# A change to a kernel

A Trainium2 kernel in raw Bass. Each change is traced through the code before it is run; then its result is given, and at the end why.

## The inputs

From the reference program:

~~~python
D_MODEL = 1024
BATCH = 1
SEQ = 1024
DEPTH = 2
GRID_W = 64
CTX_LEN = 256
ROPE_BASE = 10000.0
A_HEADS = 4
A_DQK = D_MODEL // (8 * A_HEADS)
A_DV = 2 * A_DQK
A_WIDTH = A_HEADS * A_DV
A_QK = A_HEADS * 2 * A_DQK
Q_BLOCK = 128
B_HEADS = 4
B_DK = D_MODEL // (4 * B_HEADS)
B_DV = D_MODEL // (4 * B_HEADS)
B_WIDTH = B_HEADS * B_DV
B_QK = B_HEADS * B_DK
RET_CHUNK = 128
RET_LOG_GAMMA = tuple(math.log(1.0 - 2.0 ** (-5 - h)) for h in range(B_HEADS))
C_GROUPS = 4
C_WIDTH = D_MODEL // 4
C_GW = C_WIDTH // C_GROUPS
POOL_WINDOWS = (2, 4, 8, 16)
D_WIDTH = D_MODEL // 4
CONV_K = 31
MIX_WIDTH = A_WIDTH + B_WIDTH + C_WIDTH + D_WIDTH
D_FF = ((8 * D_MODEL + 3 * 256 - 1) // (3 * 256)) * 256
COL_SIZES = (A_QK, A_WIDTH, B_QK, B_WIDTH, A_QK, B_QK, B_WIDTH, B_WIDTH, C_WIDTH, 2 * D_WIDTH)
CTX_COLS = A_QK + A_WIDTH + B_QK + B_WIDTH
IN_COLS = sum(COL_SIZES)
kernel_name = 'hybrid_diffusion_parallel_groups'
_drawn_inputs = setup_inputs
def setup_inputs(seed: int = 0) -> dict:
    key = jax.random.key(seed)
    ks = jax.random.split(key, 28)
    L, D = DEPTH, D_MODEL
    def nrm(k, shape, s):
        return jax.random.normal(k, shape, jnp.float32) * s
    def gain(k, shape):
        return 1.0 + 0.1 * jax.random.normal(k, shape, jnp.float32)
    return {
        'x': nrm(ks[0], (BATCH, SEQ, D), 1.0),
        'c': nrm(ks[1], (BATCH, D), 1.0),
        'ctx': nrm(ks[2], (BATCH, CTX_LEN, D), 1.0),
        'c_ctx': nrm(ks[3], (D,), 1.0),
        'w_ada': nrm(ks[4], (L, D, 6 * D), 0.5 * D ** -0.5),
        'b_ada': nrm(ks[5], (L, 6 * D), 0.02),
        'g_pre_mix': gain(ks[6], (L, D)),
        'g_post_mix': gain(ks[7], (L, D)),
        'g_pre_ffn': gain(ks[8], (L, D)),
        'g_post_ffn': gain(ks[9], (L, D)),
        'w_in': nrm(ks[10], (L, D, IN_COLS), D ** -0.5),
        'w_out': nrm(ks[11], (L, MIX_WIDTH, D), MIX_WIDTH ** -0.5),
        'lam_q1': nrm(ks[12], (L, A_DQK), 0.1),
        'lam_k1': nrm(ks[13], (L, A_DQK), 0.1),
        'lam_q2': nrm(ks[14], (L, A_DQK), 0.1),
        'lam_k2': nrm(ks[15], (L, A_DQK), 0.1),
        'g_subln': gain(ks[16], (L, A_DV)),
        'w_pool': nrm(ks[17], (L, C_GROUPS, C_GW, C_GW), C_GW ** -0.5),
        's_pool': 0.5 + 0.1 * jax.random.normal(ks[18], (L, C_WIDTH), jnp.float32),
        'conv_w': nrm(ks[19], (L, CONV_K, 1, D_WIDTH), CONV_K ** -0.5),
        'conv_b': nrm(ks[20], (L, D_WIDTH), 0.02),
        'conv_ln_g': gain(ks[21], (L, D_WIDTH)),
        'conv_ln_b': nrm(ks[22], (L, D_WIDTH), 0.02),
        'w_conv_out': nrm(ks[23], (L, D_WIDTH, D_WIDTH), D_WIDTH ** -0.5),
        'w_ffn_gate': nrm(ks[24], (L, D, D_FF), D ** -0.5),
        'w_ffn_up': nrm(ks[25], (L, D, D_FF), D ** -0.5),
        'w_ffn_down': nrm(ks[26], (L, D_FF, D), D_FF ** -0.5),
    }
def setup_inputs(seed=0):
    import zlib
    import numpy as np
    out = dict(_drawn_inputs(seed))
    spreads = {}
    factors = {'lam_q1': 26.857,
     'lam_k1': 5.361,
     'lam_q2': 8.0,
     'lam_k2': 200.0,
     'conv_b': 8.0,
     'conv_ln_g': 2.724,
     'conv_ln_b': 35.899,
     'g_subln': 3.816,
     's_pool': 3.522}
    for name, (base, spread) in spreads.items():
        noise = np.random.default_rng([zlib.crc32(name.encode()), seed]).standard_normal(out[name].shape)
        drawn = base * np.exp(spread * noise) if base else spread * noise
        out[name] = jnp.asarray(drawn.astype(out[name].dtype))
    for name, factor in factors.items():
        out[name] = (out[name] * factor).astype(out[name].dtype)
    return out
~~~

## The kernel

This version passes the check below. Parts that the changes do not touch are left out, as marked.

~~~python
import math
from contextlib import ExitStack
import numpy as np
import concourse.bass as bass
from concourse import mybir
ALU = mybir.AluOpType
ACT = mybir.ActivationFunctionType
AX = mybir.AxisListType
F32 = mybir.dt.float32
F16 = mybir.dt.float16
P = 128
D = 1024
KD = D // P
LAYERS = 2
CTX, LAT = 256, 1024
TOK = CTX + LAT
# ... lines 17 to 22 left out
HA, DQ, DV = 4, 32, 64
HB, DK = 4, 64
TAPS, HALF = 31, 15
PADW = HALF + CTX + HALF + LAT + HALF
# ... lines 27 to 29 left out
H, U, G, Y = 0, 8, 16, 24
# ... lines 31 to 50 left out
        last = l == LAYERS - 1
        for first in (1, 3):
# ... lines 53 to 79 left out
def build(nc, a, out):
    with ExitStack() as ctx:
        def sb(name, shape, dt=F32):
            return ctx.enter_context(nc.sbuf_tensor(name, shape, dt))
        def sem(name):
            return ctx.enter_context(nc.semaphore(name))
        R = sb("R", [P, 32, TOK])
        X = sb("X", [P, 4 * PADW])
        stage = sb("stage", [P, 2, KD, P])
        whi = sb("whi", [P, 2, KD, P], F16)
        wlo = sb("wlo", [P, 2, KD, P], F16)
        ident = sb("ident", [P, P])
        ones = sb("ones", [P, P])
        perm = sb("perm", [P, P])
        SW = sb("SW", [P, 768])
# ... lines 95 to 104 stand in the diff
        epsv = tiny[:, 1:3]
        smax = tiny[:, 4:8].rearrange("p (b c) -> p b c", b=2)
        nbias = tiny[:, 8:12].rearrange("p (b c) -> p b c", b=2)
        den = tiny[:, 12:16].rearrange("p (b c) -> p b c", b=2)
        beta = tiny[:, 24:26]
        st8 = sb("st8", [P, 4, 8])
        rl, rinv = st8[:, 3, 0:4], st8[:, 3, 4:8]
        PS = ctx.enter_context(nc.psum_tensor("PS", [P, 8, 512], F32))
        R16 = R[:, :, :].rearrange("p r t -> p (r t)").bitcast(F16).rearrange("p (r t) -> p r t", r=32)
        PSF = PS[:, :, :].rearrange("p b t -> p (b t)")
# ... lines 115 to 134 left out
        def xrow(i):
            return X[:, i * PADW:i * PADW + TOK]
# ... lines 137 to 151 left out
        vw_fwd = SW[:, 0:512]
        KV_BANKS = ((7, 4), (5, 2))
        P1 = [R[:, U + i, :] for i in range(2)]
        P2 = [R[:, U + 2 + i, :] for i in range(2)]
        Wt = [R[:, U + 4 + i, :] for i in range(2)]
# ... lines 157 to 162 stand in the diff
        wend = rtab[:, 8:16]
        g128 = rtab[:, 16:18]
        PER_LAYER = dict(
# ... lines 166 to 169 left out
            state_fwd=NTILE - 1,
            sc_ps=NTILE, masked=NTILE, y_ps=NTILE, y_mid=NTILE, y_sq=NTILE, y_var=NTILE, y_pow=NTILE, y_norm=NTILE,
            yt_ps=NTILE, yb_sum=NTILE, yb_hi=NTILE, yb_done=NTILE,
# ... lines 173 to 179 stand in the diff
        ada_landed = [sem(f"ada_landed{i}") for i in range(KD)]
        w_landed = [sem(f"w_landed{j}") for j in range(2)]
        ffn_ring_landed = [sem(f"ffn_ring_landed{j}") for j in range(2)]
        ring_landed = [sem(f"ring_landed{j}") for j in range(3)]
        for l in range(LAYERS):
            for run in (("c", "l") if l < LAYERS - 1 else ("l",)):
                for n in "scores nbias exps w wt_ps wt pv pv_out".split():
                    S[f"{n}_{run}{l}"] = sem(f"{n}_{run}_{l}")
# ... lines 188 to 210 left out
        def unit0(l, stage, part=0, half=0):
            at = l * LAYER_UNITS
            for name, q, h, n, _ in stages():
                if (name, q, h) == (stage, part, half):
                    return at
                at += n
# ... lines 217 to 222 left out
        UK = gemm_list()
# ... lines 224 to 262 left out
        def turned(p, w):
            return PS[:, 6, 0:w] if p < 2 else PSF[:, 1536 + TOK:1536 + TOK + w]
        def WTb(h, p):
            return wtb[3] if p == 0 and h % 2 else wtb[p]
# ... lines 267 to 282 stand in the diff
                body(i, i, 0)
            if n > 2 * start + 2:
                with eng.Fori(start, n // 2 - 1) as r:
# ... lines 286 to 290 left out
        def _(sp):
            sp.dma_start(small[:, :, :], a["small"]).then_inc(S["smalls"], 16)
            sp.dma_start(csil[:, :, :], a["c2"]).then_inc(S["smalls"], 16)
            sp.dma_start(T[:, 0:256], a["lam"]).then_inc(S["smalls"], 16)
            sp.dma_start(bada[:, 0:ADA_FIRST], a["b_ada"][:, 0:ADA_FIRST]).then_inc(S["b_ada"], 16)
            sp.dma_start(ones[:, :], a["ones"]).then_inc(S["smalls"], 16)
            for name, dst in (("ident", ident), ("rtab", rtab)):
                sp.dma_start(dst[:, :], a[name]).then_inc(S["consts"], 16)
            for i in range(ADA_FIRST):
                if i >= KD:
                    sp.wait_ge(S["ada_used"], i - KD + 1)
                sp.dma_start(R[:, G + i, 0:1024].rearrange("p (k m) -> p k m", k=KD), a["w_ada"][i]
                             ).then_inc(ada_landed[i % KD], 16)
            def modulation(i, j):
                sp.wait_ge(S["ada_used"], i + (ADA_F0 - 1))
                sp.dma_start(ffn_ring[j].rearrange("p (k m) -> p k m", k=KD),
                             a["w_ada"][bass.ds(i + ADA_F0, 1)].rearrange("a p k m -> p (a k) m")
                             ).then_inc(ffn_ring_landed[j], 16)
            def stream(u0, n, K, src, then=None):
                start = 0
                if u0 == 0:
                    for j in range(2):
                        sp.dma_start(stage[:, j, 0:K, :], src[j]).then_inc(w_landed[j], 16)
# ... lines 314 to 316 left out
                with sp.Fori(start, n // 2) as r:
                    for j in range(2):
                        sp.wait_ge(S["w_lo"], 2 * r + (u0 + j - 1))
                        sp.dma_start(stage[:, j, 0:K, :], src[bass.ds(2 * r + j, 1)].rearrange("a p k m -> p (a k) m")
                                     ).then_inc(w_landed[j], 16)
                        if then:
                            then(r, j)
# ... lines 324 to 330 stand in the diff
                for j in range(2):
                    sp.dma_start(R[:, Y + j, :], a["cnt"][j]).then_inc(S["cd_tab"], 16)
                sp.dma_start(SW[:, :], a["swb"][l]).then_inc(S["cd_tab"], 16)
                sp.dma_start(perm[:, :], a["permB"]).then_inc(S["cd_tab"], 16)
                sp.wait_ge(S["u_done"], rows_before(4 * l + 2, 0))
                for j in range(2):
                    sp.dma_start(xrow(2 + j), a["ropeB"][j]).then_inc(S["b_tab"], 16)
# ... lines 338 to 342 left out
                for j in range(2):
                    sp.dma_start(xrow(2 + j), a["ropeA"][j]).then_inc(S["a_tab"], 16)
                sp.dma_start(SW[:, 0:704], a["stk"]).then_inc(S["a_tab"], 16)
# ... lines 346 to 349 left out
                sp.wait_ge(S["vec_ready"], 2 * l + 1)
                n_ada = ADA_PER[l] * (LAT // P)
                sp.dma_start(bada[:, 0:n_ada], a["b_ada"][:, ada0(l):ada0(l) + n_ada]).then_inc(S["b_ada"], 16)
                with sp.Fori(0, LAT // P) as r:
                    for i in range(ADA_PER[l]):
                        j = i % ADA_SLOTS[l]
                        sp.wait_ge(S["ada_used"], ADA_PER[l] * r + (ada0(l) + i - ADA_SLOTS[l] + 1))
# ... lines 357 to 362 left out
                for q, nf in enumerate(FPARTS):
                    gu, down = a["w_gu"][l][2 * f0:2 * (f0 + nf)], a[f"w_down{q}"][l]
                    stream(unit0(l, "gu", q), 2 * nf, KD, gu)
                    if q == 0:
                        stream(unit0(l, "gu", q, 1), 2, KD, gu[0:2])
                        if l == 0:
                            sp.wait_ge(S["u_done"], rows_before(4, 0))
                            sp.wait_ge(S["vec_ready"], 2)
                            sp.dma_start(bada[:, 0:ADA_FFN], a["b_ada"][:, ADA_F0:ADA_F0 + ADA_FFN]).then_inc(S["b_ada"], 16)
# ... lines 372 to 389 left out
        def _(pe):
            mm = nc.tensor.matmul
            def gemm_unit(u, j, K, row0, t0, rows_from=None, t1=TOK, half_of=None):
# ... lines 393 to 410 left out
                last.then_inc(S["units"], 1)
            def gemm(u0, n, K, row0, t0, then=lambda i, j, r: None, rows_from=None, t1=TOK, half_of=None):
                def body(i, j, r):
                    first = isinstance(i, int) and i == 0
# ... lines 415 to 417 left out
            def per_token(k):
# ... lines 419 to 421 left out
                else:
                    pe.wait_ge(S["h_sq_used"], (KD - 1) * (H_STEPS.index(STEPS[k]) + 1))
# ... lines 424 to 426 left out
            def spread(k):
                inst, a0, a1 = STEPS[k]
                pe.wait_ge(S["diag"], k + 1)
                at = spread_to(k)
                for c0, c1 in spans(a0, a1):
                    last = mm(PSF[:, at + c0 - a0:at + c1 - a0], ones[:, :], xrow(1)[:, c0:c1], start=True, stop=True)
                last.then_inc(S["spread"], 1)
            def norm_hook(i, slots, k):
                if i == slots["sum1"]:
                    per_token(k)
                if i == slots["root1"]:
                    spread(k)
                if i == slots["sum2"]:
# ... lines 440 to 459 stand in the diff
                        k1 = min(k0 + 512, keys)
                        last = mm(slot(c)[:, k0:k1], Qst[:, 2 * h + c, bass.ds((t_first + r) * P, P)],
                                  Kst[:, 2 * h + c, k0:k1], start=True, stop=True)
                    last.then_inc(s("scores"), 1)
                def turn(r, h, p):
# ... lines 465 to 468 left out
                    if p == 2:
                        pe.wait_ge(s("exps"), 2 * n + 4 if not (isinstance(r, int) and n == 4 * nt - 1) else 2 * n + 2)
                    elif not (isinstance(r, int) and n == 0 and p == 0):
                        pe.wait_ge(s("wt"), NG * n + p)
# ... lines 473 to 477 left out
                def values(r, h, p):
                    n = 4 * r + h
                    k0, m = groups[p]
                    pe.wait_ge(s("wt"), NG * n + (p + 1))
# ... lines 482 to 485 left out
                    last.then_inc(s("pv"), 1)
                def token_major(r):
                    pe.wait_ge(s("pv_out"), 4 * r + HA)
                    for h in range(HA):
# ... lines 490 to 504 stand in the diff
                        last = nc.tensor.transpose(o_cols[:, j * P:(j + 1) * P],
                                                   AO[:, 2, :, :].rearrange("p h e -> p (h e)")[:, j * P:(j + 1) * P],
                                                   ident[:, :])
                    last.then_inc(S["ot_ps"], 1)
                def tile(r, first=False, last=False):
                    for h in range(HA):
# ... lines 511 to 515 left out
                        if h == 2 and not first:
                            token_major(r - 1)
                        if h == 3 and not first:
                            pe.wait_ge(s("pv_out"), 4 * r + 1)
                            turn_out(r - 1)
# ... lines 521 to 527 stand in the diff
                            pe.wait_ge(S["o_sum"], r + done)
                        if h == 3 and not first:
                            pe.wait_ge(S["ot_done"], r + done)
                        modulation(r, h)
                        if two:
                            for p in range(NG):
                                values(*back(r, h, 2), p)
                scores(0, 0, 0)
                tile(0, first=True)
                if nt > 2:
# ... lines 538 to 543 stand in the diff
                    for p in range(1, NG):
                        turn(nt - 1, h, p)
                    pe.wait_ge(s("pv_out"), 4 * nt - HA + h)
                    for p in range(NG):
                        values(nt - 1, h, p)
                token_major(nt - 1)
# ... lines 550 to 564 stand in the diff
                u0 = unit0(l, "in")
                pe.wait_ge(S["inv"], step_of(4 * l, int(l > 0)) + 1)
                gemm(u0, CD_UNITS, KD, U, t0, rows_from=rows_before(4 * l, int(l > 0)))
# ... lines 568 to 570 left out
                for i in range(6):
                    gemm_unit(u0 + 10 + i, i % 2, KD, U, t0)
                    for m, (row, c0, c1) in rope_turn(l, i):
                        pe.wait_ge(S["slot_free"], u0 + (8 if row < G + 4 else 12))
# ... lines 575 to 719 left out
                for run, t_first, nt, nk in attend_runs(l):
                    attend(l, run, t_first, nt, nk)
                    pe.wait_ge(S["ot_done"], tiles_before(l, run) + nt)
# ... lines 723 to 729 left out
                for q, nf, h, a0, a1, done in ffn_passes(l):
# ... lines 731 to 736 left out
                    with_ada = l == 0 and q == 0
                    gemm(unit0(l, "gu", q, h), n, KD, U, a0,
                         *([ffn_modulation] if with_ada else []), t1=a1, half_of=l,
                         **({} if q else {"rows_from": rows_before(4 * l + 2, 1)}))
                    pe.wait_ge(S["ffn_lo"], at("ffn_lo", l) + done + nf)
# ... lines 742 to 747 stand in the diff
                    for i in range(KD):
                        gemm_unit(unit0(l, "down", q, 1) + i, i % 2, nf, G, y0, None, y1)
                        norm_hook(i, OUT_SLOTS[0] if l < LAYERS - 1 else LAST_SLOTS, step_of(4 * l + 3, 0))
# ... lines 751 to 758 left out
        def _(act):
            A = nc.scalar.activation
            own = Chain(act, S["act_own"])
            def hi_part(v, j, K):
                act.wait_ge(w_landed[j], 8 * v + (16 - 8 * j))
                if not (isinstance(v, int) and v < 2):
                    act.wait_ge(S["units"], v - 1)
                A(whi[:, j, 0:K, :], stage[:, j, 0:K, :], ACT.Copy, scale=WS).then_inc(S["w_hi"], 1)
            def units(u0, n, evac):
                def body(i, j, r):
                    nxt = u0 + i + 1
                    if isinstance(i, int):
                        if nxt < len(UK):
                            hi_part(nxt, 1 - j, UK[nxt])
                    else:
                        hi_part(nxt, 1 - j, UK[u0 + 1])
# ... lines 775 to 780 stand in the diff
                A(xrow(1)[:, a0:a1], PSF[:, spread_to(k):spread_to(k) + a1 - a0], ACT.Copy).then_inc(S["inv"], 1)
            def square_row(d):
                return xrow(2 + d % 2 if d else 0)
            def square_of_h(k, d):
# ... lines 785 to 788 left out
                if d >= 3:
                    act.wait_ge(S["h_sq_used"], base + d - 2)
                A(square_row(d)[:, a0:a1], R[:, H + d, a0:a1], ACT.Square).then_inc(S["h_sq_ready"], 1)
# ... lines 792 to 813 left out
            def attend(l, run, t_first, nt, nk):
                s = lambda n: S[f"{n}_{run}{l}"]
                groups = key_groups(nk)
                NG, keys, done = len(groups), nk * P, tiles_before(l, run)
                def exps(r, h, c):
# ... lines 819 to 822 left out
                    A((P1, P2)[c][h % 2][:, 0:keys], slot(c)[:, 0:keys], ACT.Exp, scale=SCORE,
                      bias=nbias[:, h % 2, c:c + 1], accum_out=den[:, h % 2, c:c + 1]).then_inc(s("exps"), 1)
                def wt_copy(r, h, p):
                    n = 4 * r + h
                    w = groups[p][1] * P
                    act.wait_ge(s("wt_ps"), NG * n + (p + 1))
                    if p or not (isinstance(r, int) and n < 2):
                        if not (isinstance(r, int) and n == 0):
                            act.wait_ge(s("pv"), NG * n + (p + 1 - (NG if p else 2 * NG)))
                    A(WTb(h, p)[:, 0:w], turned(p, w), ACT.Copy).then_inc(s("wt"), 1)
                def pv_copy(r, h):
                    act.wait_ge(s("pv"), NG * (4 * r + h + 1))
                    if not (isinstance(r, int) and r == 0):
                        act.wait_ge(S["o_ps"], r + done)
                    A(headT[:, h, :], pv_head, ACT.Copy).then_inc(s("pv_out"), 1)
                def out_hi(r):
# ... lines 839 to 846 stand in the diff
                            for p in range(1, NG):
                                wt_copy(*back(r, h, 2), p)
                        exps(r, h, 0)
                        if h == 3 and not first:
                            out_hi(r - 1)
                        if h or not first:
                            wt_copy(*back(r, h, 1), 0)
                        exps(r, h, 1)
# ... lines 855 to 860 stand in the diff
                pv_copy(nt - 1, 2)
                for p in range(NG):
                    wt_copy(nt - 1, HA - 1, p)
                pv_copy(nt - 1, 3)
                out_hi(nt - 1)
            for d in range(KD):
                act.dma_start(R[:, H + d, :], a["x"][d]).then_inc(S["h_in"], 16)
            act.wait_ge(S["smalls"], 64)
            A(T[:, 768:784], csil[:, :, :].rearrange("p k s -> p (k s)"), ACT.Tanh, scale=0.5).then_inc(S["c_tanh"], 1)
            act.wait_ge(S["lam_dots"], 1)
            A(lamv[:, 4:8], lamv[:, 0:4], ACT.Exp).then_inc(S["lam_exp"], 1)
            act.wait_ge(S["h_in"], 16 * KD)
            for d in range(KD):
                if d >= 3:
# ... lines 875 to 882 stand in the diff
            for l in range(LAYERS):
                t0 = first_tok(l)
                sp0 = spans(t0)
# ... lines 886 to 888 left out
                for i, (kind, dst) in enumerate(kinds):
                    u = u0 + i
                    hi_part(u + 1, 1 - i % 2, KD)
                    act.wait_ge(S["units"], u + 1)
# ... lines 893 to 911 left out
                for j in range(2):
                    act.wait_ge(S["centered"], at("centered", l) + j + 1)
                    A(xrow(j)[:, t0:], R[:, Y + 6 + j, t0:], ACT.Square).then_inc(S["cd_sq"], 1)
                act.wait_ge(S["var_ps"], at("var_ps", l) + 1)
                A(xrow(2)[:, t0:], slot(1, t0), ACT.Sqrt, scale=1.0 / 256, bias=epsv[:, 1:2]).then_inc(S["ln_root"], 1)
                pool_hi(2, 4)
                for j in range(2):
                    act.wait_ge(S["zed"], at("zed", l) + j + 1)
                    A(xrow(j)[:, t0:], R[:, Y + 6 + j, t0:], ACT.Tanh, scale=0.5).then_inc(S["zed_tanh"], 1)
# ... lines 921 to 961 left out
                for v in range(A_UNITS):
# ... lines 963 to 971 left out
                    for m, (i, c0, c1) in enumerate(rotary(l)):
                        if i == v - 1:
                            act.wait_ge(S["rot"], at("rot", l) + m + 1)
                            A(arow16(i, 2 * c0, c0 + c1), T[:, 512:512 + c1 - c0], ACT.Copy).then_inc(S["rot_hi"], 1)
                for n, (m, i, j, c0, c1) in enumerate(stacks(l)):
                    if n % 2 == 0:
                        act.wait_ge(S["stk_ps"], at("stk_ps", l) + n + 1)
                        A((Kst, Qst)[i // 2][:, 4 * (i % 2) + j, c0:c1], PS[:, STACK_BANKS[n % 4], 0:c1 - c0],
                          ACT.Copy).then_inc(S["stk_act"], 1)
                for t in range(NTILE):
                    act.wait_ge(S["vt_ps"], at("vt_ps", l) + t + 1)
                    A(vtok[:, t, :], PS[:, VALUE_BANKS[t % 4], 0:256], ACT.Copy).then_inc(S["vt_done"], 1)
# ... lines 984 to 988 left out
                def y_square(inst, half, i, src, scale):
# ... lines 990 to 993 left out
                    A(square_row(i)[:, b0:b1], src, ACT.Square, scale=scale).then_inc(S["y_sq_ready"], 1)
                for half, (b0, b1) in enumerate(halves(l)):
                    for i in range(KD):
# ... lines 997 to 1000 left out
                        act.wait_ge(S["units"], u + 1)
                        y_square(4 * l + 1, half, i, slot(i % 2, b0, b1), UNS)
                        A(R[:, U + i, b0:b1], slot(i % 2, b0, b1), ACT.Copy, scale=UNS).then_inc(S["slot_free"], 1)
                for q, nf, h, a0, a1, done in ffn_passes(l):
                    def ffn_evac(i, j, r):
                        if j == 0:
                            act.wait_ge(S["slot_free"], i + (unit0(l, "gu", q, h) - 1))
                            A(xrow(1)[:, a0:a1], slot(0, a0, a1), ACT.Tanh, scale=UNS * 0.5).then_inc(S["g_tanh"], 1)
                        else:
                            act.wait_ge(S["slot_free"], i + (unit0(l, "gu", q, h) + 1))
                            A(hlr(G + r, 1, 0, a0, a1 - a0) if isinstance(r, int) else
                              R16[:, bass.ds(G + r, 1), a0:a1], xrow(3)[:, a0:a1], ACT.Copy).then_inc(S["ffn_hi"], 1)
                    if q == 0 and h == 0:
                        for i in range(2 * nf):
# ... lines 1015 to 1017 left out
                            act.wait_ge(S["units"], u + 1)
                            ffn_evac(i, i % 2, i // 2)
                        continue
# ... lines 1021 to 1029 stand in the diff
                            u = unit0(l, "down", q, half) + i
                            if u + 1 < len(UK):
                                hi_part(u + 1, 1 - i % 2, UK[u + 1])
                            if half:
# ... lines 1034 to 1045 left out
        def _(dve):
            TS, TT, STT = nc.vector.tensor_scalar, nc.vector.tensor_tensor, nc.vector.scalar_tensor_tensor
            RED = nc.vector.tensor_reduce
            own = Chain(dve, S["dve_own"])
            def lo_part(v, j, K):
                dve.wait_ge(S["w_hi"], v + 1)
                STT(wlo[:, j, 0:K, :], stage[:, j, 0:K, :], WS, whi[:, j, 0:K, :],
                    ALU.mult, ALU.subtract).then_inc(S["w_lo"], 1)
            def units(u0, n, evac, wait=True):
                def body(i, j, r):
                    nxt = u0 + i + 1
                    if isinstance(i, int):
                        if nxt < len(UK):
                            lo_part(nxt, 1 - j, UK[nxt])
                    else:
                        lo_part(nxt, 1 - j, UK[u0 + 1])
                    evac(i, j, r)
                pairs(dve, n, body)
            def inverse_root(k):
# ... lines 1065 to 1067 left out
                TS(per_tok[:, 0, 0:n], PS[:, 7, 0:n], 1.0 / D, 1e-6, ALU.mult, ALU.add).then_inc(S["mean_sq"], 1)
# ... lines 1069 to 1125 left out
            def attend(l, run, t_first, nt, nk):
                s = lambda n: S[f"{n}_{run}{l}"]
                groups = key_groups(nk)
                NG, keys, done = len(groups), nk * P, tiles_before(l, run)
# ... lines 1130 to 1137 left out
                def combine(r, h):
# ... lines 1139 to 1144 left out
                    if not (isinstance(r, int) and n < 2):
                        dve.wait_ge(s("wt_ps"), NG * n - NG)
                    STT(Wt[h % 2][:, 0:keys], P2[h % 2][:, 0:keys], beta[:, 0:1], P1[h % 2][:, 0:keys],
                        ALU.mult, ALU.add).then_inc(s("w"), 1)
                    if h == HA - 1:
                        own.link(nc.vector.reciprocal(rinv[:, :], rl[:, :]))
                def out_sum(r):
                    dve.wait_ge(S["o_ps"], r + (done + 1))
                    TT(AO[:, 0, :, :], o_cols.rearrange("p (h e) -> p h e", h=HA),
                       rinv[:, :].rearrange("p (h e) -> p h e", e=1).to_broadcast([P, HA, DV]), ALU.mult).then_inc(S["o_sum"], 1)
# ... lines 1155 to 1157 left out
                    TS(st8[:, 1, 0:4], st8[:, 0, 0:4], 1.0 / DV, 1e-5, ALU.mult, ALU.add).then_inc(S["o_var"], 1)
# ... lines 1159 to 1185 left out
                own.leave(nt - 1, per)
                combine(nt - 1, HA - 1)
                out_sum(nt - 1)
# ... lines 1189 to 1195 stand in the diff
                            bada[:, 0:n].rearrange("p (m s) -> p m s", s=1).to_broadcast([P, n, 2]), ALU.add))
                for b in range(n // KD):
                    l, m = divmod(first // KD + b, 6)
                    norm, kind = divmod(m, 3)
                    src = mod[:, 2 * KD * b:2 * KD * (b + 1)].rearrange("p (d s) -> p s d", s=2)
                    gain = sm(l, "g_post" if kind == 2 else "g_pre", KD * norm, KD).rearrange(
                        "p (s d) -> p s d", s=1).to_broadcast([P, 2, KD])
                    if kind == 0:
                        last = TS(vec[:, l, 1, norm], src, XS, None, ALU.mult)
                    elif kind == 1:
                        own.link(STT(vec[:, l, 0, norm], src, 1.0, gain, ALU.add, ALU.mult))
                        last = TS(vec[:, l, 0, norm], vec[:, l, 0, norm], XS, None, ALU.mult)
                    else:
                        last = TT(vec[:, l, 2, norm], src, gain, ALU.mult)
                last.then_inc(S["vec_ready"], 1)
            dve.wait_ge(S["smalls"], 64)
            lamq = T[:, 0:256].rearrange("p (m x e) -> p m x e", m=4, x=2)
            own.link(TT(T[:, 256:384].rearrange("p (m e) -> p m e", m=4), lamq[:, :, 0, :], lamq[:, :, 1, :], ALU.mult))
            RED(lamv[:, 0:4], T[:, 256:384].rearrange("p (m e) -> p m e", m=4), AX.X, ALU.add).then_inc(S["lam_dots"], 1)
            dve.wait_ge(S["c_tanh"], 1)
            cs = csil[:, :, :].rearrange("p k s -> p (k s)")
            own.link(STT(cs, T[:, 768:784], 1.0, cs, ALU.add, ALU.mult))
            TS(cs, cs, 0.5, None, ALU.mult).then_inc(S["csil"], 1)
            dve.wait_ge(S["lam_exp"], 1)
            dve.wait_ge(S["lam_dots"], 1)
# ... lines 1221 to 1223 left out
            own.link(TT(lamv[:, 14:16], s2[:, :, 0], s2[:, :, 1], ALU.max))
            for l in range(LAYERS):
                own.link(TS(lamv[:, 10 + l:11 + l], lamv[:, 8 + l:9 + l], -1.0, -LAM_INIT[l], ALU.mult, ALU.add))
# ... lines 1227 to 1237 stand in the diff
                sp0 = spans(t0)
                u0 = unit0(l, "in")
                NS = len(segs(l))
# ... lines 1241 to 1248 left out
                def tap(j, n):
                    for x, (p0, c0, w) in enumerate(segs(l)):
                        acc = R[:, Y + 6 + j, c0:c0 + w]
                        wv = small[:, l, bass.ds(SM_AT["conv_w"][0] + j * TAPS + n, 1)]
                        src = Xpad[:, j, bass.ds(p0 - HALF + n, w)]
                        if isinstance(n, int) and n == 0:
                            TS(acc, src, wv, sm(l, "conv_b", j), ALU.mult, ALU.add).then_inc(S["conv"], 1)
                        else:
                            dve.wait_ge(S["conv"], at("conv", l) + j * TAPS * NS + NS * n + (x + 1 - NS))
                            STT(acc, src, wv, acc, ALU.mult, ALU.add).then_inc(S["conv"], 1)
# ... lines 1259 to 1267 left out
                    def f(i, j, r):
                        for x in range(taps):
                            tap(1, taps * i + (first_tap + x))
# ... lines 1271 to 1273 left out
                for i in range(6):
# ... lines 1275 to 1278 left out
                    else:
                        dve.wait_ge(S["gate_tanh"], at("gate_tanh", l) + i - 1)
                        STT(R[:, G + 4 + i, t0:], R[:, G + 4 + i, t0:], 1.0, slot(i % 2, t0),
                            ALU.add, ALU.mult).then_inc(S["slot_free"], 1)
# ... lines 1283 to 1432 left out
                for n, (m, i, j, c0, c1) in enumerate(stacks(l)):
                    if n % 2:
                        dve.wait_ge(S["stk_ps"], at("stk_ps", l) + n + 1)
                        nc.vector.tensor_copy((Kst, Qst)[i // 2][:, 4 * (i % 2) + j, c0:c1],
                                              PS[:, STACK_BANKS[n % 4], 0:c1 - c0]).then_inc(S["stk_dve"], 1)
# ... lines 1438 to 1440 left out
                dve.wait_ge(S["vec_ready"], 2 * l + 2)
# ... lines 1442 to 1450 left out
                for q, nf, h, a0, a1, done in ffn_passes(l):
                    def ffn_evac(i, j, r):
                        if j == 0:
                            dve.wait_ge(S["g_tanh"], at("g_tanh", l) + r + (done + 1))
                            STT(xrow(2)[:, a0:a1], xrow(1)[:, a0:a1], 1.0, slot(0, a0, a1), ALU.add, ALU.mult).then_inc(S["slot_free"], 1)
                        else:
                            dve.wait_ge(S["units"], i + (unit0(l, "gu", q, h) + 1))
                            dve.wait_ge(S["slot_free"], i + unit0(l, "gu", q, h))
                            STT(xrow(3)[:, a0:a1], xrow(2)[:, a0:a1], 2.0 ** -17, slot(1, a0, a1), ALU.mult, ALU.mult).then_inc(S["slot_free"], 1)
                            dve.wait_ge(S["ffn_hi"], at("ffn_hi", l) + r + (done + 1))
                            TT(R16[:, bass.ds(G + r, 1), TOK + a0:TOK + a1], xrow(3)[:, a0:a1].rearrange("p (a t) -> p a t", a=1),
                               R16[:, bass.ds(G + r, 1), a0:a1], ALU.subtract).then_inc(S["ffn_lo"], 1)
# ... lines 1463 to 1469 left out
                    def down_evac(i, j, r):
                        if q:
                            dve.wait_ge(S["units"], i + (unit0(l, "down", q) + 1))
                            row = R[:, bass.ds(Y + i, 1), t0:]
                            STT(row, slot(j, t0).rearrange("p (a t) -> p a t", a=1), UNS, row,
                                ALU.mult, ALU.add).then_inc(S["slot_free"], 1)
                    units(unit0(l, "gu", q, h), 2 * nf, ffn_evac)
                    if q < last_q:
# ... lines 1478 to 1484 stand in the diff
                            u = unit0(l, "down", q, half) + i
                            if u + 1 < len(UK):
                                lo_part(u + 1, 1 - i % 2, UK[u + 1])
                            if half:
                                norm_slot(i, OUT_SLOTS[0] if l < LAYERS - 1 else LAST_SLOTS, k3, Y)
                            dve.wait_ge(S["units"], u + 1)
                            row = R[:, Y + i, b0:b1]
                            STT(row, slot(i % 2, b0, b1), UNS, row, ALU.mult, ALU.add).then_inc(S["slot_free"], 1)
# ... lines 1493 to 1499 left out
        def _(pool):
            TT = nc.gpsimd.tensor_tensor
            own = Chain(pool, S["pool_own"])
            def add_square(k, d):
                inst, a0, a1 = STEPS[k]
                ready, used, n = ("y_sq_ready", "y_sq_used", Y_STEPS.index(STEPS[k])) if inst % 2 else \
                    ("h_sq_ready", "h_sq_used", H_STEPS.index(STEPS[k]))
                if d == 0:
                    return
                pool.wait_ge(S[ready], KD * n + d + 1)
                if d > 1:
                    pool.wait_ge(S[used], (KD - 1) * n + d - 1)
                TT(xrow(0)[:, a0:a1], xrow(0)[:, a0:a1], xrow(2 + d % 2)[:, a0:a1], ALU.add).then_inc(S[used], 1)
# ... lines 1513 to 1517 left out
            def norm_slot(i, slots, k):
                if i == slots["root1"]:
                    root(k)
                if slots["sum2"] >= 0:
                    for d in slots["rows"][i]:
                        add_square(k + 1, d)
                if i == slots["root2"]:
                    root(k + 1)
            pool.memset(nhalf[:, :], -0.5).then_inc(S["small_const"], 1)
# ... lines 1527 to 1535 stand in the diff
                u0 = unit0(l, "in")
                pool.wait_ge(S["u_done"], rows_before(4 * l + 2, 0))
                if l:
# ... lines 1539 to 1547 left out
                for j in range(2):
                    pool.wait_ge(S["slot_free"], u0 + 3 + j)
                    src = Gpad[:, 2 + j, :]
# ... lines 1551 to 1596 left out
def _tables():
# ... lines 1598 to 1600 left out
    def rope(d):
        nf = d // 4
# ... lines 1603 to 1662 left out
    for q, nf in enumerate(FPARTS):
# ... lines 1664 to 1690 left out
~~~

## The check

Each version is built for the chip and then run in the instruction-level simulator with its race detector on. The run must end, and the outputs must be finite and agree with the reference within bounds. A version can fail by a data race, a semaphore race, a deadlock, NaN or inf, wrong values, a read of memory that it has not written, or a refusal by the build. The simulator fills memory that was never written with NaN and refuses most reads of bytes that still belong to an earlier tile.

## Change 1, to the kernel above

~~~diff
--- before.py
+++ after.py
@@ -95,10 +95,10 @@
         T = sb("T", [P, 1024])
         small = sb("small", [P, LAYERS, SM_W])
         vec = sb("vec", [P, LAYERS, 3, 2, 2, KD])
-        csil = sb("csil", [P, KD, 2])
+        cpad = sb("cpad", [P, 2 * KD + 32])
         bada = sb("bada", [P, 48])
         per_tok = sb("per_tok", [P, 2, NTILE])
-        tiny = sb("tiny", [P, 44 + DV])
+        tiny = sb("tiny", [P, 46 + DV])
         lamv = tiny[:, 8:24]
         rtab = tiny[:, 26:44]
         nhalf = tiny[:, 0:1]
@@ -157,6 +157,9 @@
         wtb = [R[:, row, c0:c0 + w] for row, c0, w in ((U + 6, 0, 512), (U + 6, 512, 512), (U + 6, 1024, 256), (U + 7, 768, 512))]
         AO = R[:, U + 7, 0:768].rearrange("p (i h e) -> p i h e", i=3, h=HA)
         halfsum = tiny[:, 44:44 + DV]
+        csil = cpad[:, 0:2 * KD].rearrange("p (k s) -> p k s", s=2)
+        pick = tiny[:, 44 + DV:46 + DV]
+        ada_rows = SW[:, 512:640]
         pv_head, o_cols = PS[:, 7, 0:P], PS[:, 7, 256:512]
         headT = SW[:, 0:512].rearrange("p (h c) -> p h c", h=HA)
         cross = rtab[:, 0:8]
@@ -173,7 +176,7 @@
             a_tab=64, perm_ps=12, rot=12, rot_hi=12, rot_lo=12, stk_ps=48, stk_act=24, stk_dve=24,
             vt_ps=NTILE, vt_done=NTILE, g_tanh=NF + FPARTS[0], ffn_hi=NF + FPARTS[0], ffn_lo=NF + FPARTS[0])
         S = {n: sem(n) for n in
-             ("consts smalls b_ada csil c_tanh lam_dots lam_exp ada_used vec_ready small_const w_hi w_lo units "
+             ("consts smalls b_ada csil c_tanh lam_dots lam_exp ada_used ada_rows ada_done vec_ready small_const w_hi w_lo units "
               "slot_free act_own dve_own pool_own h_in out_done y_sq_ready y_sq_used h_sq_ready h_sq_used sumsq mean_sq root diag spread inv u_scaled u_hi u_done h_rows "
               "o_ps o_sum o_var o_pow o_norm ot_ps ot_hi ot_done").split()}
         S |= {n: sem(n) for n in PER_LAYER}
@@ -267,16 +270,21 @@
         def back(r, h, n):
             return (r, h - n) if h >= n else (r - 1, HA + h - n)
         ADA_FIRST = 2 * KD
-        SUM_AT = 9
+        SUM_AT = 3
+        ADA_GROUP = 4
         ADA_PER = (3, 4)
         ADA_FFN = 3 * KD
         ADA_SLOTS = (3, 2)
-        ADA_COL = 7 * 512 + P
+        ADA_COL = TOK
         ADA_STEPS = ({0: (0,), 1: (1,), 3: (2,)}, {0: (0,), 1: (1,), 2: (2,), 3: (3,)})
         ring = [X[:, 2560:3584], X[:, 3584:4608], T[:, :]]
         def ada0(l):
             return ADA_FIRST + l * (ADA_PER[0] * (LAT // P) + ADA_FFN)
         ADA_F0 = ada0(1) - ADA_FFN
+        def evacuated(unit):
+            return unit - ADA_FIRST + ADA_FIRST // ADA_GROUP
+        def ada_step(l, run, h):
+            return ADA_STEPS[l].get(h, ()) if run == "l" else ()
         ffn_ring = [T[:, :], X[:, 0:1024]]
         def pairs(eng, n, body, start=0):
             for i in range(2 * start):
@@ -324,7 +332,7 @@
             for l in range(LAYERS):
                 stream(unit0(l, "in"), 2, KD, a["w_in"][l][0:2])
                 if l == 0:
-                    sp.wait_ge(S["ada_used"], ADA_FIRST)
+                    sp.wait_ge(S["ada_done"], ADA_FIRST)
                 else:
                     sp.wait_ge(S["h_rows"], rows_before(4 * l + 1, 0))
                     sp.wait_ge(S["stk_ps"], at("stk_ps", l-1) + 4 * 2 * (len(spans(0)) + len(spans(first_tok(l - 1)))))
@@ -440,20 +448,30 @@
                     per_token(k + 1)
                 if i == slots["root2"]:
                     spread(k + 1)
+            def ada_part(dst, w):
+                for k in range(KD):
+                    b = 32 * (k % 4)
+                    last = mm(dst[b:b + 32, :], cpad[:, 2 * k:2 * k + 32], w[:, k * P:(k + 1) * P],
+                              start=(k < 4), stop=(k >= 4))
+                last.then_inc(S["ada_used"], 1)
+            def ada_final(unit, dst):
+                pe.wait_ge(S["ada_rows"], unit + (evacuated(0) + 1))
+                mm(dst, ada_rows, pick, start=True, stop=True).then_inc(S["ada_done"], 1)
             def ffn_modulation(i, j, turn):
+                if not (isinstance(i, int) and i == 0):
+                    ada_final(i + (ADA_F0 - 1), PSF[:, bass.ds(2 * i + (7 * 512 - 2), 2)])
                 pe.wait_ge(ffn_ring_landed[j], 16 * turn + 16)
-                for k in range(KD):
-                    last = mm(PSF[:, bass.ds(2 * i + 3072, 2)], ffn_ring[j][:, k * P:(k + 1) * P], csil[:, k, :],
-                              start=(k == 0), stop=(k == KD - 1))
-                last.then_inc(S["ada_used"], 1)
+                ada_part(PS[:, 6, 0:P], ffn_ring[j])
             def attend(l, run, t_first, nt, nk):
                 s = lambda n: S[f"{n}_{run}{l}"]
                 groups = key_groups(nk)
                 NG, keys, done = len(groups), nk * P, tiles_before(l, run)
-                def scores(r, h, c):
+                def scores(r, h, c, shape=None):
                     n = 4 * r + h
                     if not (isinstance(r, int) and n == 0):
                         pe.wait_ge(s("exps"), 2 * n + (c - 1))
+                    if shape is not None:
+                        modulation_end(*shape)
                     if c and NG == 3 and not (isinstance(r, int) and n < 2):
                         pe.wait_ge(s("wt"), NG * n - NG)
                     for k0 in range(0, keys, 512):
@@ -490,15 +508,13 @@
                         last = mm(o_cols[:, h * DV:(h + 1) * DV], headT[:, h, :], halfsum, start=True, stop=True)
                     last.then_inc(S["o_ps"], 1)
                 def modulation(r, h):
-                    if run != "l":
-                        return
-                    for i in ADA_STEPS[l].get(h, ()):
+                    for i in ada_step(l, run, h):
                         j = i % ADA_SLOTS[l]
                         pe.wait_ge(ring_landed[j], 16 * (l + 1) * r + (LAT // P * 16 * l + 16 * (i // ADA_SLOTS[l] + 1)))
-                        for k in range(KD):
-                            last = mm(PSF[:, bass.ds(2 * ADA_PER[l] * r + (ADA_COL + 2 * i), 2)],
-                                      ring[j][:, k * P:(k + 1) * P], csil[:, k, :], start=(k == 0), stop=(k == KD - 1))
-                        last.then_inc(S["ada_used"], 1)
+                        ada_part(PS[:, 7, P:2 * P], ring[j])
+                def modulation_end(r, h):
+                    for i in ada_step(l, run, h):
+                        ada_final(ADA_PER[l] * r + (ada0(l) + i), PSF[:, bass.ds(2 * ADA_PER[l] * r + (ADA_COL + 2 * i), 2)])
                 def turn_out(r):
                     pe.wait_ge(S["o_norm"], r + (done + 1))
                     for j in range(2):
@@ -521,7 +537,10 @@
                         if h or not first:
                             turn(*back(r, h, 1), 0)
                         if h < HA - 1 or not last:
-                            scores(*((r, h + 1) if h < HA - 1 else (r + 1, 0)), 0)
+                            scores(*((r, h + 1) if h < HA - 1 else (r + 1, 0)), 0, back(r, h, 1) if h or not first else None)
+                        else:
+                            pe.wait_ge(s("exps"), 8 * nt - 1)
+                            modulation_end(r, h - 1)
                         if h > 2 or not first:
                             pe.wait_ge(s("pv_out"), 4 * r + (h - 2))
                         if h == 2 and not first:
@@ -538,6 +557,7 @@
                     with pe.Fori(1, nt - 1) as r:
                         tile(r)
                 tile(nt - 1, last=True)
+                modulation_end(nt - 1, HA - 1)
                 for h in (HA - 2, HA - 1):
                     if h == HA - 1:
                         turn(nt - 1, h, 0)
@@ -550,15 +570,21 @@
                 turn_out(nt - 1)
             pe.wait_ge(S["smalls"], 64)
             pe.wait_ge(S["csil"], 1)
-            for i in range(ADA_FIRST):
-                if i == SUM_AT:
+            pe.wait_ge(S["small_const"], 4)
+            for q in range(ADA_FIRST // ADA_GROUP):
+                if q == SUM_AT:
                     per_token(0)
-                    spread(0)
-                pe.wait_ge(ada_landed[i % KD], 16 * (i // KD + 1))
-                for k in range(KD):
-                    last = mm(PSF[:, 3072 + 2 * i:3074 + 2 * i], R[:, G + i, k * P:(k + 1) * P],
-                              csil[:, k, :], start=(k == 0), stop=(k == KD - 1))
-                last.then_inc(S["ada_used"], 1)
+                for x in range(ADA_GROUP):
+                    i = ADA_GROUP * q + x
+                    pe.wait_ge(ada_landed[i % KD], 16 * (i // KD + 1))
+                    ada_part(PS[:, 3 + q, x * P:(x + 1) * P], R[:, G + i, 0:KD * P])
+            spread(0)
+            for q in range(ADA_FIRST // ADA_GROUP):
+                pe.wait_ge(S["ada_rows"], q + 1)
+                for x in range(ADA_GROUP):
+                    i = ADA_GROUP * q + x
+                    mm(PS[:, 3, 2 * i:2 * i + 2], R[:, G + i, KD * P:KD * P + P], pick, start=True, stop=True
+                       ).then_inc(S["ada_done"], 1)
             for l in range(LAYERS):
                 t0 = first_tok(l)
                 sp0 = spans(t0)
@@ -742,6 +768,8 @@
                     if q < last_q:
                         gemm(unit0(l, "down", q), KD, nf, G, t0,
                              *([lambda i, j, r: ffn_modulation(i + 2 * nf, j, r + nf)] if with_ada else []))
+                        if with_ada:
+                            ada_final(ada0(1) - 1, PSF[:, 7 * 512 + 2 * ADA_FFN - 2:7 * 512 + 2 * ADA_FFN])
                         continue
                     for i in range(KD):
                         gemm_unit(unit0(l, "down", q) + i, i % 2, nf, G, x0, None, x1)
@@ -775,6 +803,9 @@
                     act.wait_ge(S["units"], nxt)
                     evac(i, j, r)
                 pairs(act, n, body)
+            def ada_out(unit, src):
+                act.wait_ge(S["ada_used"], unit + 1)
+                A(ada_rows, src, ACT.Copy).then_inc(S["ada_rows"], 1)
             def spread_out(k):
                 inst, a0, a1 = STEPS[k]
                 act.wait_ge(S["spread"], k + 1)
@@ -839,8 +870,13 @@
                     act.wait_ge(S["ot_ps"], r + (done + 1))
                     A(hlr(Y, 2, 0, (t_first + r) * P, P), o_cols.rearrange("p (j t) -> p j t", j=2),
                       ACT.Copy, scale=sm(l, "g_sub")).then_inc(S["ot_hi"], 1)
+                def modulation_rows(r, h):
+                    for i in ada_step(l, run, h):
+                        ada_out(ADA_PER[l] * r + (ada0(l) + i), PS[:, 7, P:2 * P])
                 def tile(r, first=False):
                     for h in range(HA):
+                        if h or not first:
+                            modulation_rows(*back(r, h, 1))
                         if h == 3 or not first:
                             pv_copy(*back(r, h, 3))
                         if h >= 2 or not first:
@@ -855,6 +891,7 @@
                 tile(0, first=True)
                 with act.Fori(1, nt) as r:
                     tile(r)
+                modulation_rows(nt - 1, HA - 1)
                 pv_copy(nt - 1, 1)
                 for p in range(1, NG):
                     wt_copy(nt - 1, HA - 2, p)
@@ -875,8 +912,12 @@
                     act.wait_ge(S["h_sq_used"], d - 2)
                 A(square_row(d), R[:, H + d, :], ACT.Square).then_inc(S["h_sq_ready"], 1)
             act.wait_ge(S["small_const"], 3)
+            for q in range(ADA_FIRST // ADA_GROUP):
+                act.wait_ge(S["ada_used"], ADA_GROUP * (q + 1))
+                A(R[:, G + ADA_GROUP * q:G + ADA_GROUP * (q + 1), KD * P:KD * P + P],
+                  PS[:, 3 + q, :].rearrange("p (x m) -> p x m", x=ADA_GROUP), ACT.Copy).then_inc(S["ada_rows"], 1)
+            spread_out(0)
             hi_part(0, 0, UK[0])
-            spread_out(0)
             act.wait_ge(S["vec_ready"], 1)
             for d in range(KD):
                 modulated(0, d)
@@ -1021,9 +1062,16 @@
                     def down_evac(i, j, r):
                         if q == 0:
                             A(R[:, bass.ds(Y + i, 1), t0:], slot(j, t0), ACT.Copy, scale=UNS).then_inc(S["slot_free"], 1)
-                    units(unit0(l, "gu", q, h), 2 * nf, ffn_evac)
+                    def with_rows(evac, first):
+                        if l or q:
+                            return evac
+                        def f(i, j, r):
+                            evac(i, j, r)
+                            ada_out(i + (ADA_F0 + first), PS[:, 6, 0:P])
+                        return f
+                    units(unit0(l, "gu", q, h), 2 * nf, with_rows(ffn_evac, 0))
                     if q < last_q:
-                        units(unit0(l, "down", q), KD, down_evac)
+                        units(unit0(l, "down", q), KD, with_rows(down_evac, 2 * nf))
                         continue
                     for half, (b0, b1) in enumerate(halves(l)):
                         for i in range(KD):
@@ -1189,7 +1237,7 @@
                 out_norm(nt - 1)
                 out_lo(nt - 1)
             def modulation(group, first, n, col):
-                dve.wait_ge(S["ada_used"], first + n)
+                dve.wait_ge(S["ada_done"], first + n)
                 dve.wait_ge(S["b_ada"], 16 * group + 16)
                 mod = T[:, 384:384 + 2 * n]
                 own.link(TT(mod.rearrange("p (m s) -> p m s", s=2), PSF[:, col:col + 2 * n].rearrange("p (m s) -> p m s", s=2),
@@ -1227,11 +1275,17 @@
                 own.link(TS(sm(l, "g_sub"), sm(l, "g_sub"), XS * (1.0 - LAM_INIT[l]), None, ALU.mult))
                 own.link(TS(sm(l, "s_pool", 0, 2), sm(l, "s_pool", 0, 2), XS, None, ALU.mult))
             own.link(TS(lamv[:, 12:14], lamv[:, 14:16], 0.0, -1.0, ALU.max, ALU.mult))
-            lo_part(0, 0, UK[0])
             dve.wait_ge(S["consts"], 32)
             TT(halfsum, ident[:, 0:DV], ident[:, DV:P], ALU.add)
+            RED(pick, ident[:, :].rearrange("p (j s) -> p s j", j=4)[:, 0:2, :], AX.X, ALU.add).then_inc(S["small_const"], 1)
+            for d in range(1, KD):
+                dve.wait_ge(S["h_sq_ready"], d + 1)
+                if d > 1:
+                    dve.wait_ge(S["h_sq_used"], d - 1)
+                TT(xrow(0), xrow(0), xrow(2 + d % 2), ALU.add).then_inc(S["h_sq_used"], 1)
             inverse_root(0)
-            modulation(0, 0, ADA_FIRST, 3072)
+            modulation(0, 0, ADA_FIRST, 1536)
+            lo_part(0, 0, UK[0])
             scale_rows(0)
             for l in range(LAYERS):
                 t0 = first_tok(l)
@@ -1478,7 +1532,7 @@
                         units(unit0(l, "down", q), KD, down_evac)
                         continue
                     if l == 0:
-                        modulation(2, ADA_F0, ADA_FFN, 3072)
+                        modulation(2, ADA_F0, ADA_FFN, 7 * 512)
                         dve.wait_ge(S["vec_ready"], 3)
                     for half, (b0, b1) in enumerate(halves(l)):
                         for i in range(KD):
@@ -1527,9 +1581,8 @@
             pool.memset(epsv[:, 0:1], 1e-6).then_inc(S["small_const"], 1)
             pool.memset(epsv[:, 1:2], 1e-5).then_inc(S["small_const"], 1)
             pool.memset(beta[:, :], 0.0)
+            pool.memset(cpad[:, 2 * KD:], 0.0).then_inc(S["small_const"], 1)
             pool.wait_ge(S["small_const"], 3)
-            for d in range(KD):
-                add_square(0, d)
             root(0)
             for l in range(LAYERS):
                 t0 = first_tok(l)
~~~

### Trace

1. The diff in order.
 - `csil` becomes a view of `cpad` [P,48], and `tiny` grows by 2 for `pick`. `ada_rows` is SW[:,512:640].
 - New semaphores are `ada_rows` and `ada_done`. `SUM_AT`, `ADA_GROUP` and `ADA_COL` (now TOK=1280) change, and helpers are added.
 - SP waits on `ada_done` in place of `ada_used`.
 - PE gets `ada_part` and `ada_final`, a new FFN modulation (banks 6 and 7), a new attention modulation (bank 7 columns 128:256, result in bank 2), a new startup loop (banks 3 to 6) and a wait `small_const` >= 4.
 - ACT gets `ada_out`, `modulation_rows`, the startup copies and `with_rows`.
 - DVE gets `ada_done` waits, a `RED` into `pick` that increments `small_const`, and the first sum of squares. `lo_part(0)` moves.
 - Pool gets a memset of `cpad[:, 2 * KD:]` that increments `small_const`, and loses its `add_square(0, d)` loop.

2. Is the arithmetic right? For k=0..7 the stationary slice is `cpad[:, 2 * k:2 * k + 32]`; the last one is 14:46, inside 48. The 32 output rows go to quadrant b=32*(k%4). k and k+4 share a quadrant, with start on k<4, so rows b and b+1 hold the two wanted partial sums; the other rows hold finite extra products. `pick` reduces ident over j at s=0,1, so pick[p,s]=1 where p%32==s. `ada_final` thus adds rows s, 32+s, 64+s and 96+s. The sum over all k comes out. The Trainium skill (PSUM page) clears bits per bank × quadrant, and each x finishes before x+1 starts, so packing four into one bank is sound.

3. Do the counts of `ada_rows` and `ada_done` hold? Startup gives `ada_rows` 4 and `ada_done` 16. `evacuated(0)` = -12, so unit 16 waits for 5, the first attention copy; unit 17 waits for 6. `ada_done` reaches 17 after unit 16. FFN unit i waits through `i + (ADA_F0 - 1)` for the previous unit, and the trailing `ada_final(ada0(1) - 1, ...)` closes the last one. Columns 2*i+3582 start at 3584 for i=1, matching `7 * 512` on DVE. These agree.

4. Can ACT overwrite `ada_rows` while PE reads it? `ada_final(u)` precedes `ada_part(u+1)` on PE, and ACT waits `ada_used` >= u+2 before the next copy. Matmuls complete in order, so this closes.

5. Startup squares: DVE now does d=1..7, waiting `h_sq_ready` >= d+1 and `h_sq_used` >= d-1, seven increments in all. ACT's `h_sq_used` waits and `per_token(0)`'s 7 still match, and later Pool use starts from 7. This closes.

6. `small_const`: who increments it? Pool memsets nhalf (1), `epsv[:, 0:1]` (2), `epsv[:, 1:2]` (3), then beta without an increment, then `pool.memset(cpad[:, 2 * KD:], 0.0).then_inc(S["small_const"], 1)` (4). DVE adds `RED(pick, ...).then_inc(S["small_const"], 1)`. That is five increments, from two engines.
 The PE wait is `pe.wait_ge(S["small_const"], 4)`. It can be met by four Pool increments with `pick` unfinished, or by three Pool increments plus the DVE one with the `cpad` zeros still unwritten.
 Is there an order between the Pool memset and the DVE `RED`? The DVE lines shown before it wait `smalls`, `c_tanh`, `lam_exp`, `lam_dots` and `consts`, none of which comes from the `cpad` memset. Three DVE lines there are left out; the old total was 3, and a wait for 3 would leave the fourth and fifth increments unordered.
 Pool's memset comes before its own `pool.wait_ge(S["small_const"], 3)`, so nothing from DVE gates it either. The old code had one engine and a count of 3; the new one has two producers and a threshold one below the total.

7. What hangs on that wait? The first matmul of the first `ada_part` takes columns 0:32 of `cpad`, with 16:32 from the memset. PE's other waits are `smalls` (DMA) and `csil` (DVE) and do not order it. So the wait is the only guard, and it can pass without the memset. `pick` has a second cover: `per_token(0)` waits `h_sq_used` >= 7, whose DVE increments follow the `RED`; the memset has none. ACT's `act.wait_ge(S["small_const"], 3)` and Pool's own wait for 3 are likewise now meetable with a DVE increment in the mix.

8. Attention, bank 7. At PE step (r,h), `modulation(r, h)` writes columns 128:256 and `values(*back(r, h, 2), p)` follows at once into `pv_head`, columns 0:128. ACT at step h+1 runs `modulation_rows(r, h)`, which waits only `ada_used`, before `pv_copy(r, h-2)`, which waits `pv`. For r=1, h=3 the copy can read bank 7 while values of head 1 are still being written. Does a wait separate them? The values wait on `wt` counts ACT made earlier; the `ada_rows` wait comes only in PE's next step. None does. By the Trainium skill's PSUM page a TensorE write beside a ScalarE read in one bank × quadrant collides even at disjoint columns. The existing waits on `o_sum` and `ot_done`, placed ahead of the modulation, keep other bank 7 readers apart, but not this one.

9. Bank 2 results at column 1280 onward share the bank with the tail of slot 0. `modulation_end` runs in `scores` after the `exps` wait, so ACT has finished reading slot 0; the last trip has an explicit `8 * nt - 1`. This closes for that reader.

10. Operand legality: 32-row outputs begin at 0, 32, 64 and 96, Pool touches only SBUF, and copies from PSUM are on ACT. Nothing is refused by the stated rules.

11. Weighing: two faults stand. The bank 7 overlap comes deep in layer 0's attention. The `small_const` ambiguity is met at startup, before any modulation matmul, and follows from the increments alone whatever the timing: a wait for 4 among five increments of two unordered engines. The forecast is that a semaphore race is reported first, with the unguarded `cpad` read as its data side and the bank conflict later.

Verdict before the run: it fails with a semaphore race (chance of passing: 6 in 100).

### Result

The version failed with a semaphore race.

~~~text
SemaphoreRace: DVE (I-15856) increments semaphore 111:small_const from 4 to 5 and is not ordered after Pool (I-19762)'s wait for it >= 3, which can be met by Pool (I-19756) (incremented it to 1), Pool (I-19757) (incremented it to 2), Pool (I-19758) (incremented it to 3) and also by Pool (I-19756) (incremented it to 1), Pool (I-19757) (incremented it to 2) and this update: on hardware the wait may pass after either.
~~~

## Trying a fix

Step 6 found it: the DVE update 4 to 5 is the `RED` into `pick`, unordered with the three Pool increments that Pool's wait for 3 counts. `RED` must follow the four Pool memsets' increments, and PE must count all five to cover zeros and `pick`.

~~~diff
--- before.py
+++ after.py
@@ -571,5 +571,5 @@
             pe.wait_ge(S["smalls"], 64)
             pe.wait_ge(S["csil"], 1)
-            pe.wait_ge(S["small_const"], 4)
+            pe.wait_ge(S["small_const"], 5)
             for q in range(ADA_FIRST // ADA_GROUP):
                 if q == SUM_AT:
@@ -1278,4 +1278,5 @@
             dve.wait_ge(S["consts"], 32)
             TT(halfsum, ident[:, 0:DV], ident[:, DV:P], ALU.add)
+            dve.wait_ge(S["small_const"], 4)
             RED(pick, ident[:, :].rearrange("p (j s) -> p s j", j=4)[:, 0:2, :], AX.X, ALU.add).then_inc(S["small_const"], 1)
             for d in range(1, KD):
~~~

The DVE increment now follows all four Pool increments, so the waits for 3 on Pool and ACT have one way to be met, and PE's wait for 5 covers both producers. The Pool memsets wait for nothing, so no cycle appears. Main risks are a fault hidden behind this one, such as the bank 7 overlap of step 8 or an order resting on left-out lines. Chance of passing: 63 in 100.

The patched version failed with a data race.

~~~text
PsumBankConflict: PSUM bank conflict (core 0): Activation READ(PS) and the earlier PE WRITE(PS) both use PSUM bank 7, partitions 0-31, and nothing orders them: the earlier instruction is PE instruction #2343 and engine Activation is only synchronized with PE instructions through #2334. Two engines may not access one 2048-byte PSUM bank within the same 32-partition quadrant at the same time, reads included and whether or not their bytes overlap (here partitions 0-63 on PE and 0-127 on Activation): the bank is one single-ported RAM per partition and the hardware does not arbitrate. On trn2 the NEFF runs to completion and NRT reports TRAINIUM_NC_ERROR_TYPE_PSUM_COLLISION (NRT_EXEC_COMPLETED_WITH_ERR, code 1004), a colliding read can return corrupted data and a colliding Activation or DVE write is mostly dropped; measured for every pairing of a PE write, an Activation read or write and a DVE read or write in one block, clean across quadrants and across banks. Order the two with a semaphore wait, or put them on different banks. (neuron-cc's scheduler fences such pairs, in a pass concourse
~~~

### A second try, on top of the first

The first fault is gone, and the bank 7 conflict of step 8 now shows. The message, whose end is cut, pairs an Activation read of partitions 0-127 with PE #2343, which writes 0-63, while Activation is synchronized only through PE #2334. These are likely a `values` matmul and the last one of `ada_part`. In PE step s `modulation` raises `ada_used` before `values` of head s-2; in step s+1 `modulation_rows` waits for `ada_used` alone and reads bank 7. The change set its call ahead of `pv_copy(*back(r, h, 3))`, which waits `pv` for exactly those values. The copy must follow that wait. Moving it there suffices in the loop, and after it ahead of `pv_copy(nt - 1, 1)` the same slip needs the same swap.

~~~diff
--- before.py
+++ after.py
@@ -876,8 +876,8 @@
                 def tile(r, first=False):
                     for h in range(HA):
+                        if h == 3 or not first:
+                            pv_copy(*back(r, h, 3))
                         if h or not first:
                             modulation_rows(*back(r, h, 1))
-                        if h == 3 or not first:
-                            pv_copy(*back(r, h, 3))
                         if h >= 2 or not first:
                             for p in range(1, NG):
@@ -892,6 +892,6 @@
                 with act.Fori(1, nt) as r:
                     tile(r)
+                pv_copy(nt - 1, 1)
                 modulation_rows(nt - 1, HA - 1)
-                pv_copy(nt - 1, 1)
                 for p in range(1, NG):
                     wt_copy(nt - 1, HA - 2, p)
~~~

The `pv` wait now precedes each row copy whenever values ran beside it; steps 0 and 1 of the first tile likely run none. PE issues those values before its next step, so no cycle appears, and `modulation_end` waits `ada_rows` before the `ada_part` and `values` writes into bank 7 that follow. The risk left is another bank conflict, chiefly bank 2, where left-out DVE code reads the results. Chance of passing: 77 in 100.

The patched version passed the check.

The first run confirms that the semaphore fault is gone; the second passed, though the patched version was not run on a chip. Its two swaps cure the conflict, but neither was tested alone. "`RED` must follow the four" is too strong: once PE waits for 5, following three is enough for the waits for 3. That PE must count all five is too strong as well: with `RED` after four, a wait for 4 covers the zeros, and `pick` has the `h_sq_used` cover of step 7. The wait for 5 also holds every `ada_part`, which never reads `pick`. Reading the `values` matmul into the message, and none in steps 0 and 1, was a guess at left-out lines.

## Why change 1 failed

The deciding rule is the message's own: a wait that different increments can meet may pass after either. An uncounted increment is safe if it is ordered after the wait or after the increments that the wait counted. Before the change, the printed increments of `small_const` came from Pool alone, in its queue order.

The second rule, on the Trainium skill's PSUM page, goes by bank and quadrant, not by bytes. Before the change the printed ScalarE reads of bank 7 in attention waited on `pv` or `ot_ps`, raised by the matmuls or transposes they read; the new row copy had only `ada_used`, which PE raises before it issues `values` into the same bank.

Harm on a chip from the semaphore is unclear. PE's wait for 4 could pass with the `cpad` zeros unwritten. In time, though, Pool's memsets stand at the head of its program, while the `RED` follows DMA and ScalarE waits, so the bad order is unlikely.

The trace in hindsight. The forecast was right, also in placing the bank conflict later. Step 6 decided the first fault. It centred on PE's wait for 4; the message names Pool's wait for 3, which step 7 lists as also exposed.

Step 7 is false in "PE's other waits are `smalls` (DMA) and `csil` (DVE)": `ada_landed[0]` >= 16 also precedes the first `ada_part`. Raised by a DMA that SP issues before any wait, it does not order the memset either.

Steps 6, 8 and 9 partly rested on left-out lines (DVE waits, PE's tile, `slot`). The first result settles step 6's doubt, and the run of the first patch bears out step 8's overlap. In the patched version `pv_copy` makes ACT wait on `pv` before each `modulation_rows` except at steps 1 and 2 of the first tile; there `modulation_end` makes PE wait for the copy before the first `values`, as far as the printed lines show.

To carry over. When a change adds an increment to a semaphore that already has waits, list every producer and every wait: a threshold below the total can be ambiguous if an increment that it does not count is ordered neither after the wait nor after the increments that it counts. When it adds an access to a PSUM bank, list every other engine's access to that bank in the same quadrants, reads included and whatever the columns, and find the wait that orders each pair.
